# A change to a kernel

A Trainium2 kernel in raw Bass. Each change is traced through the code before it is run; then its result is given, and at the end why.

## The inputs

From the reference program:

~~~python
D_MODEL = 1024
BATCH = 1
SEQ = 256
DEPTH = 2
CHUNK = 64
Q_BLOCK = 128
N_MIXERS = 3
EPS = 1e-6
RET_HEADS = 4
RET_DK = D_MODEL
RET_DV = 2 * D_MODEL
RET_HK = RET_DK // RET_HEADS
RET_HV = RET_DV // RET_HEADS
RET_IN = 2 * RET_DK + 2 * RET_DV
ROPE_BASE = 10000.0
FOX_HEADS = 16
FOX_HD = 64
FOX_W = FOX_HEADS * FOX_HD
FOX_IN = 4 * FOX_W + FOX_HEADS
FOX_FORGET_BIAS = 2.0
GLA_HEADS = 4
GLA_DK = D_MODEL // 2
GLA_DV = D_MODEL
GLA_HK = GLA_DK // GLA_HEADS
GLA_HV = GLA_DV // GLA_HEADS
GLA_RANK = 16
GLA_TAU = 16.0
GLA_IN = 2 * GLA_DK + 2 * GLA_DV + GLA_RANK
MAX_POS_OFFSET = 100000
DEEPNORM_ALPHA = (2.0 * DEPTH) ** 0.25
DEEPNORM_BETA = (8.0 * DEPTH) ** -0.25
LN_EPS = 1e-5
NEG_INF = -1e30
CONV_KERNEL = 31
SHORT_KERNEL = 3
NSA_HEADS = 16
NSA_KV_HEADS = 4
NSA_GROUP = NSA_HEADS // NSA_KV_HEADS
HEAD_DIM = D_MODEL // NSA_HEADS
CMP_BLOCK = 32
CMP_STRIDE = 16
SLC_BLOCK = 64
SLC_TOP_N = 16
SLC_FORCED_LOCAL = 2
FORCE_BONUS = 1e4
WINDOW = 512
NSA_QBLK = 64
def setup_inputs(seed=0):
    out = dict(first_inputs(seed))
    for name, value in second_inputs(seed + 1).items():
        if name != "x":
            out[name + "_2"] = value
    return out
def setup_inputs(seed=0):
    import zlib
    import numpy as np
    out = dict(_drawn_inputs(seed))
    spreads = {}
    factors = {'norm_g': 3.479,
     'fox_b_f': 3.172,
     'fox_q_gain': 8.0,
     'fox_k_gain': 8.0,
     'final_g': 48.484,
     'conf_b_dw_2': 36.952,
     'conf_ln_g_2': 93.876,
     'conf_ln_b_2': 109.505}
    for name, (base, spread) in spreads.items():
        noise = np.random.default_rng([zlib.crc32(name.encode()), seed]).standard_normal(out[name].shape)
        drawn = base * np.exp(spread * noise) if base else spread * noise
        out[name] = __import__('jax').numpy.asarray(drawn.astype(out[name].dtype))
    for name, factor in factors.items():
        out[name] = (out[name] * factor).astype(out[name].dtype)
    return out
~~~

## The kernel

This version passes the check below. Parts that the changes do not touch are left out, as marked.

~~~python
from contextlib import ExitStack
import numpy as np
import concourse.bass as bass
from concourse import mybir
F32 = mybir.dt.float32
I32 = mybir.dt.int32
ACT = mybir.ActivationFunctionType
ALU = mybir.AluOpType
AX = mybir.AxisListType
P = 128
D = 1024
KB = D // P
T = 256
NT = T // P
# ... lines 15 to 48 left out
V_MB, V_NORM, V_CB, V_CG, V_CBETA, V_SC = 0, 4, 6, 7, 8, 9
# ... lines 50 to 53 left out
C_IDENT, C_INV = 0, 128
# ... lines 55 to 70 left out
    half = RHK // 2
# ... lines 72 to 85 left out
    for at, name in ((V_NORM, "norm_g"), (V_CB, "conf_b_dw_2"), (V_CG, "conf_ln_g_2"), (V_CBETA, "conf_ln_b_2")):
# ... lines 87 to 94 left out
    half = np.tile(0.5 * np.eye(QUAD, dtype=np.float32), (STACK, 1))
# ... lines 96 to 110 left out
CHUNK_AT = {key: n for n, key in enumerate(PLAN)}
PRE = len(PLAN)
SHIFT, SCALE, GATE = range(3)
MOD_ROWS = KB // 2
# ... lines 115 to 131 left out
MOD_AT = {what: at for at, (kind, what) in enumerate(LOADS) if kind == "mod"}
# ... lines 133 to 183 left out
OUT_BANKS = {"ret_out": "ret_y", "fox_out": "fox_y", "conf_out": "conf_y", "ffn_down": "ffn_y", "sc_out": "sc_y"}
TOKEN_MAJOR = ("ret_v", "ret_g", "fox_q", "fox_k", "fox_v")
BANKS = bank_plan()
BANK_AT = {(name, i): n for n, (name, i, _) in enumerate(BANKS)}
NBANK = 8
# ... lines 189 to 212 left out
def build(nc, t, out):
# ... lines 214 to 217 left out
    with ctx:
        def sb(name, shape, dt=F32):
            return ctx.enter_context(nc.sbuf_tensor(name, shape, dt))
        def sem(name):
            return ctx.enter_context(nc.semaphore(name))
# ... lines 223 to 227 left out
        xr = sb("xr", [P, 2, KB, T], F32R)
# ... lines 229 to 238 left out
        in_scale = sb("in_scale", [P, KB])
        in_shift = sb("in_shift", [P, KB])
# ... lines 241 to 266 left out
        psum = ctx.enter_context(nc.psum_tensor("psum", [P, NBANK, 512], F32))
        def region(at, *shape):
            n = int(np.prod(shape))
            v = R[:, at:at + n]
# ... lines 271 to 275 left out
        ident = const[:, C_IDENT:C_IDENT + P]
# ... lines 277 to 279 left out
        def split_region(at, *shape):
            n = int(np.prod(shape))
            return [H[:, at + i * n:at + (i + 1) * n].rearrange("p (a b) -> p a b", a=shape[0]) for i in range(2)]
# ... lines 283 to 288 left out
        affine_t = region(6400, 4, T)
# ... lines 290 to 303 left out
        xn1 = region(8192, NT, D)
# ... lines 305 to 335 left out
        e_x = [[xr[:, i].rearrange("p k t -> p (k t)")[:, q * D:(q + 1) * D].rearrange("p (k t) -> p k t", k=KB)
# ... lines 337 to 356 left out
        weights_used = sem("weights_used")
# ... lines 358 to 366 left out
        bf_loaded = sem("bf_loaded")
        pos_loaded = sem("pos_loaded")
        rows_loaded = sem("rows_loaded")
        final_loaded = sem("final_loaded")
        decay_loaded = sem("decay_loaded")
        bank_filled = sem("bank_filled")
# ... lines 373 to 378 stand in the diff
        ffn_low = sem("ffn_low")
        sc_low = sem("sc_low")
        over_done = sem("over_done")
        emptied = {"A": sem("bank_emptied_by_scalar"), "D": sem("bank_emptied_by_vector")}
        mod_columns = sem("mod_columns")
        sumsq_ready = sem("sumsq_ready")
        root_asked = sem("root_asked")
        root_ready = sem("root_ready")
        xn_ready = sem("xn_ready")
# ... lines 388 to 436 left out
        def cols(w, at, n=COLS):
            return w.rearrange("(k p) n -> p k n", p=P)[:, :, at:at + n]
        def rows(w, at, n=ROWS):
            return w.rearrange("(r p) n -> p r n", p=P)[:, at:at + n, :]
        w_ret, w_fox = t["ret_w_in"][0], t["fox_w_in"][0]
        w_conf, w_sc = t["conf_w_in_2"][0], t["sc_w_in_2"][0]
        COL_SOURCES = {
            "ret_q": (w_ret, 0), "ret_k": (w_ret, D), "ret_v": (w_ret, 2 * D), "ret_g": (w_ret, 2 * D + RV),
            "fox_q": (w_fox, 0), "fox_k": (w_fox, D), "fox_v": (w_fox, 2 * D), "fox_g": (w_fox, 3 * D),
# ... lines 446 to 451 left out
        def as_cols(flat, n):
            return flat.rearrange("p (k n) -> p k n", k=n)
# ... lines 454 to 461 left out
        def ring_slot(at):
            s = at % RING
# ... lines 464 to 467 left out
        def pre_load(n):
            name, i = PLAN[n]
            slot = ring_slot(loaded_at(n))
            if name in COL_SOURCES:
                w, at = COL_SOURCES[name]
                width = chunk_width(n)
                return as_cols(slot, KB)[:, :, 0:width], cols(w, at + COLS * i, width)
            blocks = chunk_blocks(n)
            return as_rows(slot, ROWS)[:, 0:blocks, :], rows(ROW_SOURCES[name], ROWS * i, blocks)
# ... lines 477 to 484 left out
        def released(u):
            if unit_counted(u):
                return weights_used, sum(unit_counted(v) for v in range(u + 1))
            return bank_filled, unit_bank(u) + 1
        def used_units(n):
# ... lines 490 to 492 left out
            if name in COL_SOURCES:
                w = chunk_width(n)
                narrow = None if w == COLS else (lambda a: as_cols(a, 4)[:, :, 0:w])
                return [(0, narrow), (1, narrow)]
            blocks = chunk_blocks(n)
            return [(h, None) for h in range(2)] if blocks > 2 else [(0, None)]
# ... lines 499 to 501 left out
        def expert_unit_released(e, j, half):
            if j < 2 * PAIRS:
                if half == 0:
                    return weights_used, e * EXPERT_UNITS_COUNTED + PRE_UNITS_COUNTED + j + 1
# ... lines 506 to 520 left out
        def sweeps(eng, body, before=None, again=None, after=None):
# ... lines 522 to 538 left out
        def _(sp):
            def load(at):
# ... lines 541 to 556 left out
                sp.dma_start(dst, src).then_inc(slot_filled[at % RING], 16)
            def stack(g):
                sp.wait_ge(emptied["D"], emptied_by(BANK_AT["conf_a", g])[1])
                blocks = slice(2 * g, 2 * g + 2)
                sp.dma_start(u_rows[blocks].rearrange("k p x -> p k x"), u_pad[:, blocks, :]).then_inc(rows_out[g], 16)
# ... lines 562 to 613 left out
        def _(pe):
            mm = nc.tensor.matmul
            def take_bank(name, i):
                n = BANK_AT[name, i]
                if n >= NBANK:
                    who, count = emptied_by(n - NBANK)
                    pe.wait_ge(emptied[who], count)
                return psum[:, n % NBANK, :]
            def wait_emptied(name, i):
                who, count = emptied_by(BANK_AT[name, i])
                pe.wait_ge(emptied[who], count)
            def unit(n, half, view):
                pe.wait_ge(unit_ready, 2 * n + half + 1)
                return [view(units[:, (2 * n + half) % UNITS, i, :]) for i in range(2)]
            def product(dst, left, right, first, last):
                mm(dst, left[0], right[0], start=first, stop=False)
                mm(dst, left[0], right[1], start=False, stop=False)
                return mm(dst, left[1], right[0], start=False, stop=last)
            def transpose_in(name, src, ready=None):
                banks = [take_bank(name, g) for g in range(4)]
                for tt in range(NT):
                    if ready is not None:
                        ready(tt)
                    for g in range(4):
                        for j in range(2):
                            last = nc.tensor.transpose(banks[g][:, j * T + tt * P:j * T + (tt + 1) * P],
                                                       src[:, tt, (2 * g + j) * P:(2 * g + j + 1) * P], ident)
                        if tt == NT - 1:
                            last.then_inc(bank_filled, 1)
            def token_chunk(name, i, ready=None):
                n = CHUNK_AT[name, i]
                banks = [take_bank(name, NT * i + tt) for tt in range(NT)]
                for half in range(2):
                    w = unit(n, half, lambda a: as_cols(a, 4))
                    for tt in range(NT):
                        for k in range(4):
                            kk = 4 * half + k
                            if ready is not None and tt == 0 and k % 2 == 0:
                                ready(kk // 2)
                            left = [xr[:, h, kk, tt * P:(tt + 1) * P] for h in range(2)]
                            last = product(banks[tt], left, [a[:, k, :] for a in w], kk == 0, kk == KB - 1)
                        if half == 1:
                            last.then_inc(bank_filled, 1)
                    if half == 0:
                        last.then_inc(weights_used, 1)
            def feature_chunk(name, i, ready=None):
                n = CHUNK_AT[name, i]
                w = [unit(n, half, lambda a: as_cols(a, 4)) for half in range(2)]
                for g in range(chunk_width(n) // (2 * P)):
                    b = take_bank(name, 2 * i + g)
                    for j in range(2):
                        c = slice((2 * g + j) * P, (2 * g + j + 1) * P)
                        for k in range(KB):
                            if ready is not None and (g, j, k % 2) == (0, 0, 0):
                                ready(k // 2)
                            last = product(b[:, j * T:(j + 1) * T], [a[:, k % 4, c] for a in w[k // 4]],
                                           [xr[:, h, k, :] for h in range(2)], k == 0, k == KB - 1)
                    last.then_inc(bank_filled, 1)
            def out_product(name, src, blocks, ready, between=None):
                banks = [take_bank(OUT_BANKS[name], i) for i in range(4)]
                def block(k, tt, w, cs=(0, 1)):
                    for c in cs:
                        last = product(banks[2 * tt + c], [a[:, k, tt * P:(tt + 1) * P] for a in src],
                                       [a[:, k % 2, c * 512:(c + 1) * 512] for a in w], k == 0, k == blocks - 1)
                        if k == blocks - 1:
                            last.then_inc(bank_filled, 1)
                    return last
                def weights(k):
                    return unit(CHUNK_AT[name, k // ROWS], k % ROWS // 2, lambda a: as_rows(a, 2))
                tail = blocks % ROWS + ROWS if blocks % ROWS else ROWS
                for k in range(blocks - tail):
                    if k == ROWS and between is not None:
                        between()
                    if k % 2 == 0:
                        ready(k // 2)
# ... lines 689 to 691 left out
                    if k % 2 == 1:
                        last.then_inc(weights_used, 1)
                w = {}
                for tt, cs in ((0, (0, 1)), (1, (0,)), (1, (1,))):
                    for k in range(blocks - tail, blocks):
                        if tt == 0 and k % 2 == 0:
                            ready(k // 2)
                            w[k // 2] = weights(k)
                        last = block(k, tt, w[k // 2], cs)
                        if cs == (1,) and k % 2 == 1 and k < blocks - 1:
                            last.then_inc(weights_used, 1)
            def transpose_scaled(name, z, n):
                banks = [take_bank(name, g) for g in range(4)]
                for tt in range(NT):
                    for g in range(4):
                        if g % 2 == 0:
                            pe.wait_ge(scaled, 4 * n + 2 * tt + g // 2 + 1)
                        for j in range(2):
                            last = nc.tensor.transpose(banks[g][:, j * T + tt * P:j * T + (tt + 1) * P],
                                                       z[:, tt, (2 * g + j) * P:(2 * g + j + 1) * P], ident)
                        if tt == NT - 1:
                            last.then_inc(bank_filled, 1)
            def mod_sum(layer, j):
                b = take_bank("mod_sum", SUMS.index((layer, j)))
                pe.wait_ge(mod_summed, MODS.index((layer, j, 1)) + 1)
                acc = mod_acc[layer, j]
                if j == GATE:
                    for c in range(2):
                        if c:
                            b = take_bank("mod_sum_high", layer)
                        mm(b, ones, acc[:, c * 512:(c + 1) * 512], start=True, stop=True).then_inc(bank_filled, 1)
                else:
                    for m in range(KB):
                        last = mm(b[:, m:m + 1], acc[:, m * P:(m + 1) * P], ones[:, 0:1], start=True, stop=True)
                    last.then_inc(bank_filled, 1)
# ... lines 727 to 729 left out
            transpose_in("x0T", xn, lambda tt: pe.wait_ge(xn_ready, tt + 1))
            mod_sum(0, SHIFT)
            for name in ("ret_q", "ret_k"):
                for c in range(2):
                    feature_chunk(name, c, (lambda g: pe.wait_ge(affine_low, g + 1)) if (name, c) == ("ret_q", 0) else None)
            for c in range(4):
                if c == 3:
                    mod_sum(0, GATE)
                token_chunk("ret_v", c)
            def ret_scores(h):
                b = take_bank("ret_s", h)
# ... lines 741 to 744 left out
                last.then_inc(bank_filled, 1)
            def ret_read(h):
                wait_emptied("ret_s", h)
                p, cols_h = dec_p[:, h % 2, :], slice(h * RHV, (h + 1) * RHV)
                b = take_bank("ret_o", 2 * h)
                mm(b, p[:, 0:P], rv[:, 0, cols_h], start=True, stop=True).then_inc(bank_filled, 1)
                b = take_bank("ret_o", 2 * h + 1)
                mm(b, p[:, P:2 * P], rv[:, 0, cols_h], start=True, stop=False)
                mm(b, p[:, 2 * P:3 * P], rv[:, 1, cols_h], start=False, stop=True).then_inc(bank_filled, 1)
            for c in range(2):
                if c == 1:
                    mod_sum(1, SCALE)
                token_chunk("ret_g", c)
# ... lines 758 to 760 left out
            token_chunk("ret_g", 2)
# ... lines 762 to 768 left out
            token_chunk("ret_g", 3)
            def ret_turn(h):
                pe.wait_ge(ret_u_ready, 2 * (h + 1))
                for g in range(2 * h, 2 * h + 2):
                    b = take_bank("ret_uT", g)
                    for j in range(2):
                        for tt in range(NT):
                            last = nc.tensor.transpose(b[:, j * T + tt * P:j * T + (tt + 1) * P],
                                                       rg[:, tt, (2 * g + j) * P:(2 * g + j + 1) * P], ident)
                    last.then_inc(bank_filled, 1)
            ret_turn(0)
            ret_read(3)
# ... lines 781 to 788 stand in the diff
                for k in range(KB):
                    f = b[:, 2 * tt * FH:2 * (tt + 1) * FH]
                    mm(f, xr[:, 0, k, tt * P:(tt + 1) * P], wf_r[:, k, :], start=(k == 0), stop=False)
                    last = mm(f[:, 0:FH], xr[:, 1, k, tt * P:(tt + 1) * P], wf_r[:, k, 0:FH], start=False, stop=(k == KB - 1))
            last.then_inc(bank_filled, 1)
            token_chunk("fox_q", 1)
            for c in range(2):
                token_chunk("fox_k", c)
            for c in range(2):
                token_chunk("fox_v", c)
# ... lines 799 to 803 left out
            b = take_bank("fox_cum", 0)
            for at in (0, QUAD):
                rows_at = b[at:at + FH]
# ... lines 807 to 809 left out
            last.then_inc(bank_filled, 1)
            wait_emptied("fox_q", 3)
# ... lines 812 to 814 left out
            def fox_scores(h):
                b = take_bank("fox_s", h)
# ... lines 817 to 823 left out
                last.then_inc(bank_filled, 1)
            def fox_turn(h):
                b = take_bank("fox_pT", h)
                pe.wait_ge(probs_ready, h + 1)
                for j in range(3):
                    last = nc.tensor.transpose(b[:, j * P:(j + 1) * P], prob[:, h % 2, j * P:(j + 1) * P], ident)
                last.then_inc(bank_filled, 1)
            def fox_read(pair):
                b = take_bank("fox_o", pair)
                wait_emptied("fox_pT", 2 * pair + 1)
                for j in range(2):
                    h = 2 * pair + j
                    p, o, f = probT[:, h % 4, :], b[FD * j:FD * (j + 1), :], slice(h * FD, (h + 1) * FD)
                    mm(o[:, 0:T], fv[:, 0, f], p[:, 0:T], start=True, stop=False)
                    last = mm(o[:, P:T], fv[:, 1, f], p[:, T:3 * P], start=False, stop=True)
                last.then_inc(bank_filled, 1)
# ... lines 840 to 855 left out
            for n, k8 in enumerate(CONV_BY_TENSOR):
                b = take_bank("conf_taps", k8)
# ... lines 858 to 863 left out
                last.then_inc(bank_filled, 1)
            for g in range(4):
                tt, half = g // 2, g % 2
                b = take_bank("conf_cT", g)
# ... lines 868 to 872 left out
                for j in range(4):
                    last = nc.tensor.transpose(b[:, j * P:(j + 1) * P], conv[:, 4 * half + j, tt * P:(tt + 1) * P], ident)
                last.then_inc(bank_filled, 1)
# ... lines 876 to 888 left out
            b = take_bank("routeT", 0)
# ... lines 890 to 893 left out
            last.then_inc(bank_filled, 1)
            wait_emptied("routeT", 0)
            b = take_bank("route", 0)
            for tt in range(NT):
                last = nc.tensor.transpose(b[:, tt * NE:(tt + 1) * NE], scoresT[:, tt * P:(tt + 1) * P], ident[0:NE, 0:NE])
            last.then_inc(bank_filled, 1)
            chosen = rt[:, 9]
            pe.wait_ge(mask_ready, 1)
            b = take_bank("rank", 0)
# ... lines 903 to 906 left out
            mm(b[:, 2 * NE:3 * NE], ones, chosen[:, 1, :], start=False, stop=True).then_inc(bank_filled, 1)
            pe.wait_ge(emptied["A"], ALL_EMPTIED["A"])
# ... lines 909 to 927 left out
            def wide_product(e, q, j, first=False):
# ... lines 929 to 931 left out
                elif j == 0:
                    pe.wait_ge(gather_emptied, e + 1)
                pe.wait_ge(gate_emptied if j % 2 == 0 else up_emptied, e * PAIRS + j // 2 + 1)
                for half in range(2):
                    if first and half == 1:
                        pe.wait_ge(gather_emptied, 1)
                    w = expert_unit(e, q, j, half, lambda a: as_cols(a, 4))
                    for k in range(4):
                        kk = 4 * half + k
                        last = product(b, [a[:, kk, :] for a in e_x[q]], [a[:, k, :] for a in w], kk == 0, kk == KB - 1)
                    last.then_inc(weights_used if half == 0 else gu_filled, 1)
            def expert(e, q, more, number):
# ... lines 944 to 946 left out
                def turn_hidden(c):
                    pe.wait_ge(up_emptied, e * PAIRS + c + 3)
                    b = turn_bank(turn_index(c, more, number))
                    for j in range(4):
                        last = nc.tensor.transpose(b[:, j * P:(j + 1) * P],
                                                   e_ht[:, (q * PAIRS + c) % 2, j * P:(j + 1) * P], ident)
                    last.then_inc(turn_filled, 1)
                for j in range(1, 2 * PAIRS):
# ... lines 955 to 957 left out
                    elif j == 3:
# ... lines 959 to 965 left out
                def down(k, c, w):
                    return product(psum[:, c, :], [a[:, k, :] for a in e_h],
                                   [a[:, k % 2, c * 512:(c + 1) * 512] for a in w], k == 0, k == EB - 1)
                def scatter(c):
                    for tt in range(NT):
                        for part in range(2):
                            last = mm(psum[:, 2 * tt + c, :], e_selT[:, tt * P:(tt + 1) * P],
# ... lines 973 to 975 left out
                for k in range(EB):
                    if k == 2 * ROWS:
                        if by_matmul(e, more, number):
                            b = turn_bank(PAIRS - 1)
                            pe.wait_ge(sel_ready, matmul_returns(e, number) + 2)
                            for tt in range(NT):
                                last = nc.tensor.transpose(b[:, tt * P:(tt + 1) * P], e_sel[q][:, tt, :], ident)
# ... lines 983 to 994 left out
                    elif k % 2 == 1 and k < EB - 1:
                        last.then_inc(weights_used, 1)
                if late:
                    last.then_inc(down_first, 1)
                for k, w in late.items():
# ... lines 1000 to 1003 left out
                    if k % 2 == 1 and k < EB - 1:
                        last.then_inc(weights_used, 1)
# ... lines 1006 to 1020 left out
        def _(act):
# ... lines 1022 to 1033 left out
            def bank(name, i):
                n = BANK_AT[name, i]
                act.wait_ge(bank_filled, n + 1)
                return psum[:, n % NBANK, :]
            def pairs(b):
                return b.rearrange("p (j n) -> p j n", j=2)
            def wait_emptied(name, i):
                who, count = emptied_by(BANK_AT[name, i])
                act.wait_ge(emptied[who], count)
            split = [0]
            def highs_until(n):
                for m in range(split[0], n + 1):
                    parts = used_units(m)
                    for half, narrow in parts:
                        if m == 0 and half == 0:
                            act.wait_ge(first_half, 16)
                        elif m < PRE:
                            act.wait_ge(slot_filled[loaded_at(m) % RING], 16 * (loaded_at(m) // RING + 1))
                        else:
                            act.wait_ge(half_filled[expert_slot(2 * (m - PRE) + half)], 16)
                        if 2 * m + half >= UNITS:
                            act.wait_ge(*released(2 * m + half - UNITS))
                        src, dst = unit_parts(m, half)
                        if narrow:
# ... lines 1058 to 1065 stand in the diff
                                         accum_out=sumsq[:, tt:tt + 1]).then_inc(sumsq_ready, 1)
            def affine(i):
                for g in range(4):
                    b = pairs(bank(f"x{i}T", g))
                    n = 4 * i + g
                    if n >= 2:
                        act.wait_ge(affine_low, n - 1)
                    for j in range(2):
                        k = 2 * g + j
# ... lines 1075 to 1080 stand in the diff
                for tt in range(NT):
                    i = ROOTS.index(f"{name}_{tt}")
                    act.wait_ge(root_ready, i + 1)
                    for half in range(2):
                        part = z[:, tt, half * 512:(half + 1) * 512]
                        act.wait_ge(centred, 4 * n + 2 * tt + half + 1)
                        nc.scalar.activation(part, part, ACT.Identity, scale=root_out[:, i % 2, 0:1]).then_inc(scaled, 1)
            def shifted_high(name, dst, n):
                for g in range(4):
                    b = pairs(bank(name, g))
                    for j in range(2):
                        k = 2 * g + j
                        last = nc.scalar.activation(dst[:, k, :], b[:, j, :], ACT.Identity, bias=vec[:, k, V_LB + n:V_LB + n + 1])
                    last.then_inc(bank_high, 1)
            def high_in(name, dst, n=4, first=0):
                for g in range(first, n):
                    nc.scalar.copy(dst[:, 2 * g:2 * g + 2, :], pairs(bank(name, g))).then_inc(bank_high, 1)
# ... lines 1098 to 1100 left out
            square_rows(xn)
# ... lines 1102 to 1107 left out
            affine(0)
# ... lines 1109 to 1117 left out
            for c in range(4):
                for tt in range(NT):
                    nc.scalar.copy(rv[:, tt, c * 512:(c + 1) * 512], bank("ret_v", 2 * c + tt)
                                   ).then_inc(emptied["A"], 1)
                highs_until(CHUNK_AT["ret_v", c] + 2)
            def ret_scale(h):
                act.wait_ge(root_ready, ROOTS.index(f"ret{h}") + 1)
                wait_emptied("ret_o", 2 * h + 1)
                for tt in range(NT):
                    u = rg[:, tt, h * RHV:(h + 1) * RHV]
                    nc.scalar.activation(u, u, ACT.Identity, scale=root_out[:, ROOTS.index(f"ret{h}") % 2, tt:tt + 1]
                                         ).then_inc(ret_u_ready, 1)
            for c in range(4):
# ... lines 1131 to 1133 left out
                for tt in range(NT):
                    nc.scalar.activation(rg[:, tt, c * 512:(c + 1) * 512], bank("ret_g", 2 * c + tt), ACT.Silu
                                         ).then_inc(emptied["A"], 1)
                if c == 1:
                    act.dma_start(decay, t["decay"].rearrange("p (h n) -> p h n", h=RH)).then_inc(decay_loaded, 16)
                if c < 3:
                    highs_until(CHUNK_AT["ret_g", c] + 2)
            high_in("ret_uT", ruT[0], 6)
            highs_until(CHUNK_AT["ret_g", 3] + 2)
# ... lines 1143 to 1151 stand in the diff
                    for tt in range(NT):
                        i = 2 * c + tt
                        n = 4 * s + i
                        b = bank(name, i)
                        if n >= 2:
                            act.wait_ge(fox_sq_used, n - 1)
                        nc.scalar.activation(fsq[:, n % 2, :], b, ACT.Square).then_inc(fox_sq, 1)
                    highs_until(CHUNK_AT[name, c] + 2)
                if s == 0:
# ... lines 1161 to 1163 left out
                    nc.scalar.activation(logf_t[:, 1, :], logf_t[:, 1, :], ACT.Ln, bias=1.0).then_inc(logf_mid, 1)
            for c in range(2):
                for tt in range(NT):
                    nc.scalar.copy(fv[:, tt, c * 512:(c + 1) * 512], bank("fox_v", 2 * c + tt)
                                   ).then_inc(emptied["A"], 1)
                highs_until(CHUNK_AT["fox_v", c] + 2)
            for c in range(2):
                for g in range(2 * c, 2 * c + 2):
                    nc.scalar.activation(fgT[:, 2 * g:2 * g + 2, :], pairs(bank("fox_g", g)), ACT.Silu
                                         ).then_inc(emptied["A"], 1)
                if c == 0:
                    highs_until(CHUNK_AT["fox_g", c] + 2)
            for g in range(4):
                for odd in range(2):
                    last = nc.scalar.activation(fqT[odd][:, 2 * g:2 * g + 2, :], pairs(bank("fox_qT", g)), ACT.Identity,
                                                scale=qk_gain[:, odd:odd + 1])
                last.then_inc(emptied["A"], 1)
            for i in range(FH + 2):
                if i < FH:
                    act.wait_ge(logits_ready, i + 1)
                    if i >= 2:
                        act.wait_ge(bank_filled, BANK_AT["fox_pT", i - 2] + 1)
                    b = bank("fox_s", i)
                    nc.scalar.activation(prob[:, i % 2, 0:P], b[:, 0:P], ACT.Exp,
                                         bias=mx[:, i % 2, 0:1], accum_out=rsum[:, i % 2, 0:1])
                    nc.scalar.activation(prob[:, i % 2, P:3 * P], b[:, P:3 * P], ACT.Exp,
                                         bias=mx[:, i % 2, 1:2], accum_out=rsum[:, i % 2, 1:2]).then_inc(emptied["A"], 1)
                if i >= 2:
                    h = i - 2
                    if h >= 4:
                        act.wait_ge(bank_filled, BANK_AT["fox_o", (h - 4) // 2] + 1)
                    nc.scalar.copy(probT[:, h % 4, :], bank("fox_pT", h)[:, 0:3 * P]).then_inc(emptied["A"], 1)
# ... lines 1196 to 1198 left out
            square_rows(xn1, lambda tt: wait_emptied("fox_y", 2 * tt + 1))
# ... lines 1200 to 1204 left out
            def take_taps(k8):
                nc.scalar.activation(conv[:, k8, :], bank("conf_taps", k8)[:, 0:T], ACT.Identity,
                                     bias=vec[:, k8, V_CB:V_CB + 1]).then_inc(emptied["A"], 1)
            high_in("x2T", xr[:, 0])
            highs_until(CHUNK_AT["fox_out", 1] + 2)
            for c in range(2):
                for i in range(2):
                    nc.scalar.activation(half_gate[:, c, 2 * i:2 * i + 2, :], pairs(bank("conf_g", 2 * c + i)), ACT.Tanh,
                                         scale=0.5).then_inc(emptied["A"], 1)
# ... lines 1214 to 1218 left out
            for g in range(4):
                b = pairs(bank("conf_nT", g))
                if g >= 2:
                    act.wait_ge(conf_low, g - 1)
                tmp = pairs(conf_t[:, g % 2, :])
                for j in range(2):
                    k = 2 * g + j
                    last = nc.scalar.activation(tmp[:, j, :], b[:, j, :], ACT.Silu,
                                                scale=vec[:, k, V_CG:V_CG + 1], bias=vec[:, k, V_CBETA:V_CBETA + 1])
                last.then_inc(emptied["A"], 1)
            highs_until(CHUNK_AT["conf_out", 1] + 1)
            scale_rows("mix0", z_mix0, 0)
            shifted_high("x3T", xr[:, 0], 0)
            highs_until(CHUNK_AT["conf_out", 1] + 2)
            for c in range(6):
                for i in range(2 * c, min(2 * c + 2, FB // 2)):
                    if c >= 2:
                        wait_emptied("ffn_up", i - 4)
                    nc.scalar.activation(ffn_s[:, c % 2, 2 * (i % 2):2 * (i % 2) + 2, :], pairs(bank("ffn_gate", i)),
                                         ACT.Silu).then_inc(emptied["A"], 1)
# ... lines 1239 to 1245 left out
            shifted_high("x4T", xr[:, 0], 1)
# ... lines 1247 to 1249 left out
            for c in range(2):
                for i in range(2):
                    nc.scalar.copy(sc_c[:, c, 2 * i:2 * i + 2, :], pairs(bank("sc_c", 2 * c + i))
                                   ).then_inc(emptied["A"], 1)
# ... lines 1254 to 1257 left out
            for g in range(4):
                b = pairs(bank("x5T", g))
                for j in range(2):
                    k = 2 * g + j
                    last = nc.scalar.activation(x5T[:, k, :], b[:, j, :], ACT.Identity, bias=vec[:, k, V_LB + 2:V_LB + 3])
                last.then_inc(emptied["A"], 1)
# ... lines 1264 to 1269 left out
            def high(e, q, j):
# ... lines 1271 to 1280 left out
            def expert(e, q, more, number):
                def turned(c):
# ... lines 1283 to 1305 left out
                if by_matmul(e, more, number):
                    for c in range(2):
# ... lines 1308 to 1311 left out
                        nc.scalar.copy(e_y[0][:, c * 512:(c + 1) * 512], psum[:, c, :]).then_inc(down_high, 1)
                else:
                    act.wait_ge(down_filled, e + 1)
                    nc.scalar.copy(y_row, psum[:, 0:2, :].rearrange("p b n -> p (b n)")).then_inc(down_emptied, 1)
# ... lines 1316 to 1326 left out
            nc.scalar.copy(e_x[0][0][:, 0:4, :], psum[:, 0, :].rearrange("p (k t) -> p k t", k=4)).then_inc(first_high, 1)
            act.wait_ge(gather_filled, 1)
            nc.scalar.copy(e_x[0][0][:, 4:8, :], psum[:, 1, :].rearrange("p (k t) -> p k t", k=4)).then_inc(gather_high, 1)
            sweeps(act, expert, start_second)
        @block.gpsimd
        def _(pool):
# ... lines 1333 to 1335 left out
            for n, name in enumerate(ROOTS):
# ... lines 1337 to 1340 left out
                if name == "mix1_1":
# ... lines 1342 to 1344 left out
                    for k in range(2):
                        for tt in range(NT):
                            at = bass.IndirectOffsetOnAxis(place[:, k, tt:tt + 1], 0)
                            nc.gpsimd.indirect_dma_start(x_rows.rearrange("e p d -> (e p) d"), at, x[:, tt, :], None
# ... lines 1349 to 1351 left out
                    for k in range(2):
                        if k == 1:
                            pool.wait_ge(returned, NT)
                        for tt in range(NT):
                            at = bass.IndirectOffsetOnAxis(back[:, k, tt:tt + 1], 0)
                            nc.gpsimd.indirect_dma_start(x[:, tt, :], None, y_rows.rearrange("e p d -> (e p) d"), at
# ... lines 1358 to 1361 left out
        def _(dve):
            v = nc.vector
            steps = [0]
            def step(ins):
                steps[0] += 1
                ins.then_inc(vector_step, 1)
                dve.wait_ge(vector_step, steps[0])
            def bank(name, i):
                n = BANK_AT[name, i]
                dve.wait_ge(bank_filled, n + 1)
                return psum[:, n % NBANK, :]
            def pairs(b):
                return b.rearrange("p (j n) -> p j n", j=2)
            def wait_emptied(name, i):
                who, count = emptied_by(BANK_AT[name, i])
                dve.wait_ge(emptied[who], count)
            def low(dst, src, high):
                return v.tensor_tensor(dst, src, high.bitcast(F32), ALU.subtract)
            split = [0]
            def low_half(m, half):
                dve.wait_ge(unit_high, 2 * m + half + 1)
                src, dst = unit_parts(m, half)
                low(dst[1], src, dst[0]).then_inc(unit_ready, 1)
            def lows_until(n):
                for m in range(split[0], n + 1):
                    parts = used_units(m)
                    for half, narrow in parts:
# ... lines 1389 to 1392 left out
                        low(dst[1], src, dst[0]).then_inc(unit_ready, 3 - len(parts))
                split[0] = max(split[0], n + 1)
            def low_in(name, dst, n=4, first=0):
                for g in range(first, n):
                    dve.wait_ge(bank_high, high_count(BANK_AT[name, g]))
                    low(dst[1][:, 2 * g:2 * g + 2, :], pairs(bank(name, g)), dst[0][:, 2 * g:2 * g + 2, :]
                        ).then_inc(emptied["D"], 1)
            xr_parts = [xr[:, 0], xr[:, 1]]
            def ask_root(name, src, scale, eps):
                n = ROOTS.index(name)
                w = ROOT_WIDTH.get(name, NT)
                v.tensor_scalar(root_in[:, n % 2, 0:w], src, scale, eps, ALU.mult, ALU.add).then_inc(root_asked, 1)
# ... lines 1405 to 1427 left out
            def modulation(layer, j, half):
                at = MOD_AT[layer, j, half]
                n = SUMS.index((layer, j))
                w = as_rows(ring_slot(at), MOD_ROWS)
                acc = mod_acc[layer, j]
                if half == 0 and n >= 2:
                    before = SUMS[n - 1 if (layer, j) == (1, GATE) else n - 2]
                    name, i = ("mod_sum_high", before[0]) if before[1] == GATE else ("mod_sum", SUMS.index(before))
                    dve.wait_ge(bank_filled, BANK_AT[name, i] + 1)
                dve.wait_ge(slot_filled[at % RING], 16 * (at // RING + 1))
                for k in range(MOD_ROWS):
                    scale = c_act[:, MOD_ROWS * half + k:MOD_ROWS * half + k + 1]
                    if half == 0 and k == 0:
                        last = v.tensor_scalar(acc, w[:, k, :], scale, None, ALU.mult)
                    else:
                        last = v.scalar_tensor_tensor(acc, w[:, k, :], scale, acc, ALU.mult, ALU.add)
# ... lines 1444 to 1459 left out
                    wait_emptied("mod_sum_high", layer)
                else:
                    v.tensor_tensor(mod_col[:, layer, j * KB:(j + 1) * KB], bank("mod_sum", n)[:, 0:KB],
                                    vec[:, :, V_MB + 2 * layer + j], ALU.add).then_inc(emptied["D"], 1)
                    wait_emptied("mod_sum", n)
            def rms(name, n, tt):
# ... lines 1466 to 1473 stand in the diff
                v.scalar_tensor_tensor(in_scale[:, :], mod_col[:, i, KB:2 * KB], 1.0, vec[:, :, V_NORM + i], ALU.add, ALU.mult
                                       ).then_inc(mod_columns, 1)
            def split_affine(i):
                for g in range(4):
                    wait_emptied(f"x{i}T", g)
# ... lines 1479 to 1486 stand in the diff
                    v.tensor_tensor(xi, xi, y_tmp[:, i % 2, :], ALU.add).then_inc(emptied["D"], 1)
            angles()
            dve.wait_ge(c_ready, 1)
            modulation(0, SCALE, 0)
            modulation(0, SCALE, 1)
            normalise("rms0", 0, xn)
# ... lines 1493 to 1499 left out
            split_affine(0)
            lows_until(1)
            dve.wait_ge(trig_ready, 1)
            for name, dst in (("ret_q", rq), ("ret_k", rk)):
                for h in range(RH):
                    b = pairs(bank(name, h))
# ... lines 1506 to 1526 left out
            def ret_decay(h):
# ... lines 1528 to 1530 left out
                if h >= 2:
                    dve.wait_ge(bank_filled, BANK_AT["ret_o", 2 * (h - 2) + 1] + 1)
# ... lines 1533 to 1563 left out
                                           ).then_inc(emptied["D"], 1)
                wait_emptied("ret_o", 2 * h + 1)
            for h in range(RH - 1):
                ret_head(h)
            low_in("ret_uT", ruT, 2)
            ret_head(RH - 1)
            low_in("ret_uT", ruT, 6, 2)
# ... lines 1571 to 1579 stand in the diff
                dve.wait_ge(small_loaded, 6 * 16)
                dve.wait_ge(bf_loaded, 16)
                f3 = f.rearrange("p (t h) -> p t h", t=NT)
                b = bank("fox_f", 0)[:, 0:2 * NT * FH].rearrange("p (t j h) -> p t j h", t=NT, j=2)
                step(v.tensor_tensor(f3, b[:, :, 0, :], bf_row[:, :].unsqueeze(1).to_broadcast([P, NT, FH]), ALU.add))
                v.tensor_tensor(f3, f3, b[:, :, 1, :], ALU.add).then_inc(emptied["D"], 1)
                wait_emptied("fox_f", 0)
# ... lines 1587 to 1610 left out
            unit_heads("fox_q", "fq", fq_tok, 0)
# ... lines 1612 to 1622 left out
            v.tensor_copy(ident_r, ident)
            v.tensor_tensor(pick_r, ident[:, 0:FH], ident[:, QUAD:QUAD + FH], ALU.add)
# ... lines 1625 to 1631 left out
            for g in range(4):
                v.tensor_copy(fkT[:, 2 * g:2 * g + 2, :], pairs(bank("fox_kT", g))).then_inc(emptied["D"], 1)
            for i in range(FH + 3):
# ... lines 1635 to 1649 left out
                if i >= 4 and i % 2 == 0:
# ... lines 1651 to 1654 left out
                    low(fuT[1][:, g, :], u, fuT[0][:, g, :]).then_inc(emptied["D"], 1)
            lows_until(CHUNK_AT["fox_out", 1] + 1)
            gated_residual("fox_y")
# ... lines 1658 to 1667 left out
            def diagonals(n):
                k8 = CONV_BY_TENSOR[n]
                if n >= DIAGS:
                    dve.wait_ge(bank_filled, BANK_AT["conf_taps", k8 - DIAGS] + 1)
# ... lines 1672 to 1691 left out
            for c in range(2):
                lows_until(CHUNK_AT["conf_g", c] + 2)
                for g in range(2 * c, 2 * c + 2):
                    wait_emptied("conf_g", g)
                    v.scalar_tensor_tensor(u_pad[:, 2 * g:2 * g + 2, TAPS - 1:TAPS - 1 + T], half_gate[:, c, 2 * (g % 2):2 * (g % 2) + 2, :],
                                           1.0, pairs(bank("conf_a", g)), ALU.add, ALU.mult).then_inc(emptied["D"], 1)
# ... lines 1698 to 1753 left out
            def shifted_low(name, dst, n):
                for g in range(4):
                    dve.wait_ge(bank_high, high_count(BANK_AT[name, g]))
# ... lines 1757 to 1776 left out
            for c in range(6):
                lows_until(CHUNK_AT["ffn_gate", c] + 2)
                for i in range(2 * c, min(2 * c + 2, FB // 2)):
# ... lines 1780 to 1785 left out
                    low(ffn_h[1][:, 2 * i:2 * i + 2, :], pairs(h), ffn_h[0][:, 2 * i:2 * i + 2, :]).then_inc(ffn_low, 1)
# ... lines 1787 to 1794 left out
            for c in range(2):
                lows_until(CHUNK_AT["sc_c", c] + 2)
                for g in range(2 * c, 2 * c + 2):
                    wait_emptied("sc_c", g)
                    v.tensor_tensor(ch[:, 2 * g:2 * g + 2, STAPS - 1:], sc_c[:, c, 2 * (g % 2):2 * (g % 2) + 2, :],
                                    pairs(bank("sc_h", g)), ALU.mult).then_inc(emptied["D"], 1)
# ... lines 1801 to 1808 left out
                for g in range(2 * c, 2 * c + 2):
                    u = sc_t[:, 2 * (g % 2):2 * (g % 2) + 2, :]
                    v.tensor_tensor(u, u, pairs(bank("sc_b", g)), ALU.mult).then_inc(emptied["D"], 1)
                    wait_emptied("sc_b", g)
                    step(v.tensor_copy(sc_uT[0][:, 2 * g:2 * g + 2, :], u))
                    low(sc_uT[1][:, 2 * g:2 * g + 2, :], u, sc_uT[0][:, 2 * g:2 * g + 2, :]).then_inc(sc_low, 1)
# ... lines 1815 to 1880 left out
            def low_unit(e, q, j):
                for half in range(2):
                    dve.wait_ge(unit_high, e * (2 * PER_EXPERT) + 2 * (PRE + j) + half + 1)
                    dst, src = expert_unit_parts(q, j, half, 1)
                    low(dst, src, expert_unit_parts(q, j, half, 0)[0]).then_inc(unit_ready, 1)
# ... lines 1886 to 1894 left out
            def expert(e, q, more, number):
# ... lines 1896 to 1906 left out
                def turned(c):
# ... lines 1908 to 1911 left out
                for c in range(PAIRS):
# ... lines 1913 to 1917 left out
                    v.tensor_tensor(e_ht[:, (q * PAIRS + c) % 2, :], e_s[:, (q * PAIRS + c) % 2, :],
                                    psum[:, 4 + (q * 2 * PAIRS + 2 * c + 1) % 4, :], ALU.mult).then_inc(up_emptied, 1)
# ... lines 1920 to 1936 left out
                if by_matmul(e, more, number):
                    for c in range(2):
                        dve.wait_ge(down_high, 2 * n + c + 1)
                        cs = slice(c * 512, (c + 1) * 512)
                        low(e_y[1][:, cs], psum[:, c, :], e_y[0][:, cs]).then_inc(down_low if c == 0 else down_emptied, 1)
# ... lines 1942 to 2030 left out
~~~

## The check

Each version is built for the chip and then run in the instruction-level simulator with its race detector on. The run must end, and the outputs must be finite and agree with the reference within bounds. A version can fail by a data race, a semaphore race, a deadlock, NaN or inf, wrong values, a read of memory that it has not written, or a refusal by the build. The simulator fills memory that was never written with NaN and refuses most reads of bytes that still belong to an earlier tile.

## Change 1, to the kernel above

~~~diff
--- before.py
+++ after.py
@@ -373,6 +373,8 @@
         unit_high = sem("unit_high")
         unit_ready = sem("unit_ready")
         affine_low = sem("affine_low")
+        first_tile_turned = sem("first_tile_turned")
+        first_tile_affine = sem("first_tile_affine")
         bank_high = sem("bank_high")
         wf_ready = sem("wf_ready")
         conf_low = sem("conf_low")
@@ -781,8 +783,34 @@
             for h in range(1, RH - 1):
                 ret_turn(h)
             out_product("ret_out", ruT, RV // P, lambda g: wait_emptied("ret_uT", g), lambda: ret_turn(RH - 1))
-            transpose_in("x1T", xn1, lambda tt: pe.wait_ge(xn_ready, NT + tt + 1))
-            token_chunk("fox_q", 0, lambda g: pe.wait_ge(affine_low, 4 + g + 1))
+            turned = [take_bank("x1T", g) for g in range(4)]
+            def turn_tile(tt):
+                pe.wait_ge(xn_ready, NT + tt + 1)
+                for g in range(4):
+                    for j in range(2):
+                        last = nc.tensor.transpose(turned[g][:, j * T + tt * P:j * T + (tt + 1) * P],
+                                                   xn1[:, tt, (2 * g + j) * P:(2 * g + j + 1) * P], ident)
+                    last.then_inc(first_tile_turned if tt == 0 else bank_filled, 1)
+            turn_tile(0)
+            n = CHUNK_AT["fox_q", 0]
+            banks = [take_bank("fox_q", tt) for tt in range(NT)]
+            w = []
+            for tt in range(NT):
+                for half in range(2):
+                    if tt == 0:
+                        if half == 1:
+                            turn_tile(1)
+                        w.append(unit(n, half, lambda a: as_cols(a, 4)))
+                    for k in range(4):
+                        kk = 4 * half + k
+                        if k % 2 == 0:
+                            pe.wait_ge(affine_low, 4 + 4 * tt + kk // 2 + 1)
+                        last = product(banks[tt], [xr[:, h, kk, tt * P:(tt + 1) * P] for h in range(2)],
+                                       [a[:, k, :] for a in w[half]], kk == 0, kk == KB - 1)
+                    if half == 1:
+                        last.then_inc(bank_filled, 1)
+                    elif tt == 1:
+                        last.then_inc(weights_used, 1)
             b = take_bank("fox_f", 0)
             pe.wait_ge(wf_ready, 2)
             for tt in range(NT):
@@ -1058,8 +1086,8 @@
                             src, dst = narrow(src), [narrow(d) for d in dst]
                         nc.scalar.copy(dst[0], src).then_inc(unit_high, 3 - len(parts))
                 split[0] = max(split[0], n + 1)
-            def square_rows(junk, ready=None):
-                for tt in range(NT):
+            def square_rows(junk, ready=None, tiles=range(NT)):
+                for tt in tiles:
                     if ready is not None:
                         ready(tt)
                     nc.scalar.activation(junk[:, tt, :], x[:, tt, :], ACT.Square, scale=float(D) ** -0.5,
@@ -1075,6 +1103,21 @@
                         last = nc.scalar.activation(affine_t[:, 2 * (g % 2) + j, :], b[:, j, :], ACT.Identity,
                                                     scale=in_scale[:, k:k + 1], bias=in_shift[:, k:k + 1])
                     last.then_inc(emptied["A"], 1)
+            def affine_tile(tt, blocks):
+                at = slice(tt * P, (tt + 1) * P)
+                for g in blocks:
+                    b = pairs(psum[:, BANK_AT["x1T", g] % NBANK, :])
+                    if tt == 0:
+                        act.wait_ge(first_tile_turned, g + 1)
+                    else:
+                        act.wait_ge(bank_filled, BANK_AT["x1T", g] + 1)
+                    if tt == 0 or g >= 2:
+                        act.wait_ge(affine_low, 4 + 4 * tt + g - 1)
+                    for j in range(2):
+                        k = 2 * g + j
+                        last = nc.scalar.activation(affine_t[:, 2 * (g % 2) + j, at], b[:, j, at], ACT.Identity,
+                                                    scale=in_scale[:, k:k + 1], bias=in_shift[:, k:k + 1])
+                    last.then_inc(emptied["A"] if tt == 1 else first_tile_affine, 1)
             def wait_mod_columns(i):
                 act.wait_ge(mod_columns, i + 1)
             def scale_rows(name, z, n):
@@ -1143,9 +1186,12 @@
             ret_scale(RH - 1)
             high_in("ret_uT", ruT[0], 8, 6)
             highs_until(CHUNK_AT["ret_out", 3] + 1)
-            square_rows(xn1, lambda tt: wait_emptied("ret_y", 2 * tt + 1))
+            square_rows(xn1, lambda tt: wait_emptied("ret_y", 2 * tt + 1), [0])
             wait_mod_columns(1)
-            affine(1)
+            affine_tile(0, range(2))
+            square_rows(xn1, lambda tt: wait_emptied("ret_y", 2 * tt + 1), [1])
+            affine_tile(0, range(2, 4))
+            affine_tile(1, range(4))
             highs_until(CHUNK_AT["ret_out", 3] + 2)
             for s, name in enumerate(("fox_q", "fox_k")):
                 for c in range(2):
@@ -1466,8 +1512,8 @@
                 dve.wait_ge(sumsq_ready, NT * n + tt + 1)
                 ask_root(f"{name}_{tt}", sumsq[:, tt:tt + 1], 1.0, RMS_EPS)
                 return root(f"{name}_{tt}")[:, 0:1]
-            def normalise(name, n, dst):
-                for tt in range(NT):
+            def normalise(name, n, dst, tiles=range(NT)):
+                for tt in tiles:
                     v.tensor_scalar(dst[:, tt, :], x[:, tt, :], rms(name, n, tt), None, ALU.mult).then_inc(xn_ready, 1)
             def input_affine(i):
                 v.tensor_copy(in_shift[:, :], mod_col[:, i, 0:KB])
@@ -1479,8 +1525,18 @@
                     a, high = affine_t[:, 2 * (g % 2):2 * (g % 2) + 2, :], xr[:, 0, 2 * g:2 * g + 2, :]
                     step(v.tensor_copy(high, a))
                     low(xr[:, 1, 2 * g:2 * g + 2, :], a, high).then_inc(affine_low, 1)
-            def gated_residual(name):
-                for i in range(4):
+            def split_tile(tt, blocks):
+                at = slice(tt * P, (tt + 1) * P)
+                for g in blocks:
+                    if tt == 0:
+                        dve.wait_ge(first_tile_affine, g + 1)
+                    else:
+                        wait_emptied("x1T", g)
+                    a, high = affine_t[:, 2 * (g % 2):2 * (g % 2) + 2, at], xr[:, 0, 2 * g:2 * g + 2, at]
+                    step(v.tensor_copy(high, a))
+                    low(xr[:, 1, 2 * g:2 * g + 2, at], a, high).then_inc(affine_low, 1)
+            def gated_residual(name, banks=range(4)):
+                for i in banks:
                     xi = x[:, i // 2, (i % 2) * 512:(i % 2 + 1) * 512]
                     step(v.tensor_tensor(y_tmp[:, i % 2, :], bank(name, i), gate[:, (i % 2) * 512:(i % 2 + 1) * 512],
                                          ALU.mult))
@@ -1571,9 +1627,13 @@
             lows_until(CHUNK_AT["ret_out", 1])
             low_in("ret_uT", ruT, 8, 6)
             lows_until(CHUNK_AT["ret_out", 3] + 1)
-            gated_residual("ret_y")
-            normalise("rms1", 1, xn1)
-            split_affine(1)
+            gated_residual("ret_y", range(3))
+            normalise("rms1", 1, xn1, [0])
+            gated_residual("ret_y", [3])
+            split_tile(0, range(2))
+            normalise("rms1", 1, xn1, [1])
+            split_tile(0, range(2, 4))
+            split_tile(1, range(4))
             lows_until(CHUNK_AT["ret_out", 3] + 2)
             f = logf_t[:, 0, :]
             def forget_gates():
~~~

### Trace

1. The diff in order, without judgement.
- Semaphores: adds `first_tile_turned` and `first_tile_affine`.
- PE: replaces `transpose_in("x1T", ...)` and `token_chunk("fox_q", 0, ...)` with `turn_tile(0)`, then `fox_q` chunk 0 tile by tile, with `turn_tile(1)` between the two halves of tile 0. It touches the four x1T banks, two fox_q banks, `xn1`, `xr`, `xn_ready`, `affine_low`, `bank_filled` and `weights_used`.
- ACT: `square_rows` takes a tile list, and a new `affine_tile` reads x1T banks into column halves of `affine_t`. The order becomes square 0, affine tile 0 g 0-1, square 1, affine tile 0 g 2-3, affine tile 1 g 0-3.
- DVE: `normalise` and `gated_residual` take lists, and a new `split_tile` writes column halves of `xr`. The order becomes residual 0-2, normalise 0, residual 3, split(0) g 0-1, normalise 1, split(0) g 2-3, split(1) g 0-3.

2. Do the new waits form a cycle?
- DVE residual 0-2 raises the emptied count past ret_y 1, so ACT squares tile 0 (`sumsq_ready` 3). DVE normalises tile 0 (`xn_ready` 3).
- PE runs `turn_tile(0)` (`first_tile_turned` 1..4), and ACT runs affine g 0 and 1. DVE does residual 3, then split g 0 and 1 (`affine_low` 5 and 6).
- ACT square 1 needs only ret_y 3 emptied, then `sumsq_ready` 4. DVE normalises tile 1 (`xn_ready` 4).
- PE needs `affine_low` 5 and 6 for kk 0 and 2, then `xn_ready` 4. All are supplied, so no engine waits on something queued behind itself.

3. Are the residual and normalise split safely? Normalise 0 reads `x[:, 0]`, written by residual 0 and 1. `rms` waits `sumsq_ready` 3, and ACT gives that only after `wait_emptied("ret_y", 1)`. Normalise 1 waits `sumsq_ready` 4, behind `wait_emptied("ret_y", 3)`. Residual 3 uses `y_tmp[:, 1]`, last used by residual 1; residual 2's completed `step` instruction lies between. The order of the `emptied["D"]` increments is unchanged.

4. Is `affine_t` overwritten early? The wait is `4 + 4 * tt + g - 1`.
- Tile 0: g 0 waits 3, g 1 waits 4, both met by the first affine's four increments. g 2 waits 5 (split g 0 done, same slot), and g 3 waits 6.
- Tile 1: g 0 and 1 have no wait, but write columns 128..255, which tile 0 does not use and which the first affine finished at `affine_low` 4. g 2 waits 9 and g 3 waits 10, the splits of tile 1 g 0 and 1. Each slot closes.

5. Does PE read `xr` in time? Tile 0 waits 5, 6, 7, 8 for kk 0, 2, 4, 6; tile 1 waits 9..12. The splits raise exactly those values in that order, and `xr` columns of the other tile are disjoint. `step` orders the high copy before the subtraction that reads it.

6. PE counts. `turn_tile(1)` raises `bank_filled` four times before either fox_q bank, preserving the bank order. The fox_q banks then add one each. `weights_used` gets one increment, after tile 1's half 0, when that unit's last read has completed. Half 1 goes by `bank_filled` through `released`; `unit_bank` is left out. Transposes inside the open fox_q bank 0 group write other banks, so they cannot clear its bits: the Trainium skill's PSUM page limits a `first_mm` clear to the written bank and quadrants.

7. `in_scale` and `in_shift` are read after `wait_mod_columns(1)`, now before square 1. The old DVE sequence ran from `gated_residual` straight to `split_affine(1)`, so the call to `input_affine(1)` lies earlier in DVE's queue. Nothing in the new order delays it.

8. The x1T banks now get two fills each: `turn_tile(0)` writes columns `j * T` to `j * T + 127`, `turn_tile(1)` the other half. ACT reads tile 0's half by `b[:, j, at]`. Is each ACT read of tile 0 finished before PE writes that same bank again?
- Banks g 0 and 1: `turn_tile(1)` waits `xn_ready` 4. That comes from normalise 1, queued on DVE after split(0) g 0 and 1, which waited `first_tile_affine` 1 and 2. Those reads are complete first. Closed.
- Banks g 2 and 3: ACT reads them in `affine_tile(0, range(2, 4))`, queued after square 1. Their completion signals are `first_tile_affine` 3 and 4, awaited only in `split_tile(0, range(2, 4))`, queued on DVE after normalise 1. So `xn_ready` 4 does not imply them.

9. Does any other PE wait cover banks 2 and 3? Before `turn_tile(1)` PE has waited `affine_low` 5 and 6 only, and `xn_ready` 4. `affine_low` 7 and 8, which would imply those reads, are awaited for kk 4 and 6, after `turn_tile(1)`. `unit(n, 1)` is also after it, and `unit(n, 0)` waits for a `unit_ready` that DVE raises in `lows_until(CHUNK_AT["ret_out", 3] + 1)`, before `gated_residual` and so before any `first_tile_affine` wait. `take_bank` ran once, before `turn_tile(0)`, and covers only the former tenant.
- In the other direction, ACT g 2 waits `first_tile_turned` 3 and `affine_low` 5; g 3 waits 4 and 6. None follows a tile 1 transpose.
- The root path goes square 1, DVE `ask_root`, `root_ready`, normalise 1, `xn_ready` 4, PE. It starts at ACT's square, with the bank 2 and 3 reads still to come on ACT. The two sides are unordered.

10. Do disjoint columns excuse it? Both accesses span all 128 partitions in the same 2 KiB bank. The skill's PSUM page says a TensorE write beside a ScalarE read of one bank and quadrant collides even at disjoint columns, and asks for guarding by bank. Before the change, ACT read an x1T bank only after its last transpose. In time, the reads probably take about as long as the root round trip plus normalise 1, so overlap is possible but not certain. A check by ordering finds it regardless.

11. Remaining places. Tile 1 reads wait `bank_filled` for their bank, after its final write. `xn1` tile 1 is squared, normalised and transposed in a chained order. The new transposes use `ident` and fp32 PSUM as before, so no new operand form appears.

12. Weighing. No deadlock, count error or value error follows from the printed lines. The one fault is in banks g 2 and 3 of x1T: PE's tile 1 transposes against ACT's tile 0 affine reads, with nothing ordering them. Values would likely be correct if the timing is kind, since the columns differ. The expected first failure is a PSUM bank conflict reported by the race detector. The residual doubt is whether it compares by ordering and by bank, or only on actual overlap.

Verdict before the run: it fails with a data race (chance of passing: 17 in 100).

### Result

The version failed with a data race.

~~~text
PsumBankConflict: PSUM bank conflict (core 0): PE WRITE(psum) and the earlier Activation READ(psum) both use PSUM bank 4, partitions 0-31, and nothing orders them: the earlier instruction is Activation instruction #100 and engine PE is only synchronized with Activation instructions through #98.
Prior Instruction I-12695 : ACT Activation out=[dt.float32@R_51_set+6656:[[15360, 128], [1, 128]]] in=[dt.float32@psum_set+2304:[[4096, 128], [1, 128]], dt.float32@in_shift_set+5:[[8, 128], [1, 1]], dt.float32@in_scale_set+5:[[8, 128], [1, 1]], 0] func=ActivationFunctionType.Identity  update:S[first_tile_affine]++1
Current Instruction I-2987 :  PE Matmult out=[dt.float32@psum_set+2176:[[4096, 128], [1, 128]]] in=[dt.float32@const_set:[[785, 128], [1, 128]], dt.float32@R_51_set+9728:[[15360, 128], [1, 128]]] start_tensor_calc=True stop_tensor_calc=True is_transpose=True tile_size=(128, 128) tile_position=(0, 0) 
~~~

## Trying a fix

Steps 8 and 9 found it. `psum_set+2304` is bank 4, `g` 2, `j` 1 of tile 0, read by ACT #100; `psum_set+2176` is PE's tile 1 write, same bank. `xn_ready` 4 carries PE only through #98. `g` 3 has the same gap; `turn_tile(1)` must await `first_tile_affine` `g + 1` per bank.

~~~diff
--- before.py
+++ after.py
@@ -788,4 +788,6 @@
                 pe.wait_ge(xn_ready, NT + tt + 1)
                 for g in range(4):
+                    if tt == 1:
+                        pe.wait_ge(first_tile_affine, g + 1)
                     for j in range(2):
                         last = nc.tensor.transpose(turned[g][:, j * T + tt * P:j * T + (tt + 1) * P],
~~~

Each tile 1 transpose now follows the last ACT read of tile 0 in its own bank. No cycle appears: affine g 2 and 3 need `first_tile_turned` 3 and 4 and `affine_low` 5 and 6, all raised without tile 1's transposes. No count changes. The remaining risk is a second fault hidden behind the first, in the unprinted placement of `y_tmp` or in `unit_bank`; the printed orders look closed, so passing is likely. Chance of passing: 84 in 100.

The patched version passed the check.

The run confirms the order between PE's tile 1 transposes and ACT's tile 0 reads; the patched version was not run on a chip. The patch cures the fault. The waits for `g` 0 and 1 add no order beyond step 8's. It gives up overlap: in `turn_tile(1)` the transposes of `g` 2 and 3 now wait for ACT's tile 0 reads of their banks, and the tile 0 products of `kk` 4 and 5, queued behind them, follow the `g` 3 read too. Those of `kk` 6 and 7 already followed it through `affine_low` 8.

## Why change 1 failed

The deciding rule, from the Trainium skill's PSUM page and the message, is that two engines need ordering per bank and quadrant, even at disjoint columns. By that page an overlap on a chip raises `PSUM_COLLISION` and can return wrong read data; whether the two overlap in time was not run. The original kernel finished both tiles' transposes into a bank before `bank_filled` let ACT read it.

The trace in hindsight. The forecast of a data race was right. Steps 8, 9 and 10 decided it and hold.

The result settles the doubt in step 12: the detector objects to missing order by bank, on disjoint columns. The message names one bank. The same gap at `g` 3 follows from the code, and no run tested it alone.

Step 6 left `unit_bank` open as unprinted, and step 7 inferred that `input_affine(1)` is called in left-out lines before `gated_residual`. The old sequence did not run straight from there to `split_affine(1)`, since `normalise` stood between; `normalise` does not call `input_affine`, so the inference is unchanged. The patched version passed with both as they were. The time comparison in step 10 was a guess, and the verdict did not need it.

To carry over. When a PSUM bank is filled in two parts so that a reader can start on the first, check, for each bank in which both parts touch a common quadrant, that the write of the second part and the read of the first are ordered, one after the other's completion, because disjoint columns do not separate two engines within a bank and quadrant.
